# A change to a kernel

A Trainium2 kernel in raw Bass. Each change is traced through the code before it is run; then its result is given, and at the end why.

## The inputs

From the reference program:

~~~python
D_MODEL = 1024
BATCH = 1
SEQ = 1024
DEPTH = 1
CHUNK = 64
PLE_DIM = 256
EPS = 1e-6
A_HEADS = 8
A_HEAD_DIM = 64
A_WIDTH = A_HEADS * A_HEAD_DIM
A_LOOKBACK = 8
A_BAND = A_LOOKBACK + 1
REL_CLIP = 128
N_REL = 2 * REL_CLIP + 1
B_HEADS = 4
B_KEY_DIM = 128
B_VAL_DIM = 128
B_QK_WIDTH = B_HEADS * B_KEY_DIM
B_V_WIDTH = B_HEADS * B_VAL_DIM
CONV_WIDTH = 4
B_CONV_CH = 2 * B_QK_WIDTH + B_V_WIDTH
D_FF = ((8 * D_MODEL // 3 + 255) // 256) * 256
N_BRANCH = 2
SPLIT_A = 3 * A_WIDTH
SPLIT_CONV = SPLIT_A + B_CONV_CH
SPLIT_Z = SPLIT_CONV + B_V_WIDTH
SPLIT_BETA = SPLIT_Z + B_HEADS
SPLIT_DECAY = SPLIT_BETA + B_HEADS
D_IN = SPLIT_DECAY + N_BRANCH * D_MODEL
kernel_name = "hybrid_chunked_attn_gated_deltanet_block"
_drawn_inputs = setup_inputs
def setup_inputs(seed: int = 0) -> dict:
    key = jax.random.key(seed)
    ks = jax.random.split(key, 24)
    f32 = jnp.float32
    def nrm(k, shape, scale):
        return jax.random.normal(k, shape, f32) * scale
    def gain(k, shape):
        return 1.0 + 0.1 * jax.random.normal(k, shape, f32)
    x = jax.random.normal(ks[0], (BATCH, SEQ, D_MODEL), f32)
    p = jax.random.normal(ks[1], (DEPTH, BATCH, SEQ, PLE_DIM), f32)
    g_mix = gain(ks[2], (DEPTH, D_MODEL))
    w_in = nrm(ks[3], (DEPTH, D_MODEL, D_IN), D_MODEL ** -0.5)
    conv_w = nrm(ks[4], (DEPTH, CONV_WIDTH, B_CONV_CH), CONV_WIDTH ** -0.5)
    a_log = jnp.log(jax.random.uniform(ks[5], (DEPTH, B_HEADS), f32, 1.0, 16.0))
    dt = jnp.exp(jax.random.uniform(ks[6], (DEPTH, B_HEADS), f32,
                                    np.log(1e-3), np.log(1e-1)))
    dt_bias = dt + jnp.log(-jnp.expm1(-dt))
    rel_bias = nrm(ks[7], (DEPTH, A_HEADS, N_REL), 0.1)
    w_onorm = gain(ks[8], (DEPTH, B_VAL_DIM))
    w_branch_a = nrm(ks[9], (DEPTH, A_WIDTH, D_MODEL), A_WIDTH ** -0.5)
    w_branch_b = nrm(ks[10], (DEPTH, B_V_WIDTH, D_MODEL), B_V_WIDTH ** -0.5)
    w_out = nrm(ks[11], (DEPTH, D_MODEL, D_MODEL), D_MODEL ** -0.5)
    g_ffn = gain(ks[12], (DEPTH, D_MODEL))
    w_gate_up = nrm(ks[13], (DEPTH, D_MODEL, 2 * D_FF), D_MODEL ** -0.5)
    w_down = nrm(ks[14], (DEPTH, D_FF, D_MODEL), D_FF ** -0.5)
    g_ple = gain(ks[15], (DEPTH, D_MODEL))
    w_ple_gate = nrm(ks[16], (DEPTH, D_MODEL, D_MODEL), D_MODEL ** -0.5)
    w_ple_proj = nrm(ks[17], (DEPTH, PLE_DIM, D_MODEL), PLE_DIM ** -0.5)
    g_final = gain(ks[18], (D_MODEL,))
    return {"x": x, "p": p, "g_mix": g_mix, "w_in": w_in, "conv_w": conv_w,
            "a_log": a_log, "dt_bias": dt_bias, "rel_bias": rel_bias, "w_onorm": w_onorm,
            "w_branch_a": w_branch_a, "w_branch_b": w_branch_b, "w_out": w_out,
            "g_ffn": g_ffn, "w_gate_up": w_gate_up, "w_down": w_down,
            "g_ple": g_ple, "w_ple_gate": w_ple_gate, "w_ple_proj": w_ple_proj,
            "g_final": g_final}
def setup_inputs(seed=0):
    import zlib
    import numpy as np
    out = dict(_drawn_inputs(seed))
    spreads = {}
    factors = {'rel_bias': 8.0, 'g_ple': 3.601}
    for name, (base, spread) in spreads.items():
        noise = np.random.default_rng([zlib.crc32(name.encode()), seed]).standard_normal(out[name].shape)
        drawn = base * np.exp(spread * noise) if base else spread * noise
        out[name] = __import__('jax').numpy.asarray(drawn.astype(out[name].dtype))
    for name, factor in factors.items():
        out[name] = (out[name] * factor).astype(out[name].dtype)
    return out
~~~

## The kernel

This version passes the check below. Parts that the changes do not touch are left out, as marked.

~~~python
import numpy as np
import concourse.bass as bass
from concourse import mybir
from contextlib import ExitStack
S, D, P = 1024, 1024, 128
KT = D // P
HALF = 512
TOK_TILES = S // P
CHUNK = 64
A_HEADS, A_DIM, LOOKBACK, REL_CLIP = 8, 64, 8, 128
PAIRS = A_HEADS // 2
WINDOW = 5 * P
B_HEADS, B_DIM = 4, 128
CONV = 4
D_FF = 2816
GROUPS = D_FF // (2 * P)
EPS = 1e-6
NEG = -1e30
C_IDENT, C_ONES, C_CUM, C_CHUNK, C_MASK, C_LEVEL = 0, 128, 256, 384, 512, 640
LEVELS = (1, 2, 4, 8, 16, 32)
C_EPS = C_LEVEL + 128 * len(LEVELS)
C_QKS = C_EPS + 1
N_CONST = C_QKS + 12
P_GMIX, P_GFFN, P_GPLE, P_GFIN, P_CONV = 0, 8, 16, 24, 32
P_ONORM = P_CONV + 12 * CONV
P_ALOG, P_DTB = P_ONORM + 1, P_ONORM + 5
N_PARAM = P_ONORM + 9
BLK_A, BLK_G, BLK_M = 13, 29, 45
BLK_O = BLK_M + 8
BLK_F = BLK_O + 8
BLK_P = BLK_F + 6 * GROUPS
N_BLK = BLK_P + 2 + 16
JOB_A, JOB_G, JOB_M = BLK_A, BLK_G, BLK_M
JOB_O = JOB_M + 2 * 8
FILL_B = (1, 4, 2) + (2, 2) * 4 + (1, 2) + (1, 1, 1, 2, 1)
FILL_A = (4, 3, 3, 3, 3, 3, 3, 3, 2, 2, 2, 2, 2, 2, 2, 2, 2, 2, 3)
JOB_F = JOB_O + 8
JOB_T = JOB_F + 4 + 12 * (GROUPS - 1)
JOB_P = JOB_T + 8
def ffn_jobs(i):
    if isinstance(i, int) and i == 0:
        return [JOB_F + c for c in range(4)], []
    base = JOB_F + 4 + (i - 1) * 12
    return [base + 3 * c for c in range(4)], [base + 3 * (n // 2) + 1 + n % 2 for n in range(8)]
def ple_block(m):
    return BLK_P + m + (2 if m else 0)
def cuts(counts):
    ends = [sum(counts[:n + 1]) for n in range(len(counts))]
    return list(zip([0] + ends, ends))
def hybrid_block(nc, x_t, p_t, blocks, consts_d, params_d, bias_d, out_t, spill):
    f32, f32r = mybir.dt.float32, mybir.dt.float32r
    ALU, ACT, AX = mybir.AluOpType, mybir.ActivationFunctionType, mybir.AxisListType
    ds = bass.ds
    ctx = ExitStack()
    with ctx:
        BASE = 16512
        K = 1024
        def at(name, shape, dt, offset):
            return nc.alloc_sbuf_tensor_at(name, shape, dt, offset=BASE + offset)
        def sem(name):
            return ctx.enter_context(nc.semaphore(name))
# ... lines 62 to 76 left out
        mixb = at("mixb", [P, 12, S], f32, 96 * K)
        x_sb = at("x_sb", [P, 8, S], f32, 128 * K)
        raw = [at(f"raw{s}", [P, 1024], f32, 160 * K + 4 * K * s) for s in range(2)]
        w_hi = [at(f"w_hi{s}", [P, 8, P], f32r, 168 * K + 8 * K * s) for s in range(2)]
        w_lo = [at(f"w_lo{s}", [P, 8, P], f32r, 172 * K + 8 * K * s) for s in range(2)]
        consts = at("consts", [P, N_CONST], f32, 184 * K)
        params = at("params", [P, N_PARAM], f32, 190 * K)
# ... lines 84 to 87 left out
        def tiny(name, n, dt=f32):
            off[0] += 32
            return at(name, [P, n], dt, off[0] - 32)
# ... lines 91 to 105 left out
        def four(name):
            return at(name, [P, 4, P], f32, next(spot))
# ... lines 108 to 145 left out
        def heads(a):
            return a.unsqueeze(1).to_broadcast([P, 4, P])
        acc = [ctx.enter_context(nc.psum_tensor(f"acc{n}", [P, HALF], f32)) for n in range(2)]
        pair_a = ctx.enter_context(nc.psum_tensor("pair_a", [P, 1024], f32))
        pair_b = ctx.enter_context(nc.psum_tensor("pair_b", [P, 1024], f32))
        one = [ctx.enter_context(nc.psum_tensor(f"one{n}", [P, HALF], f32)) for n in range(2)]
        def bank(n):
            t = (pair_a, pair_a, pair_b, pair_b, one[0], one[1])[n]
            c = (0, HALF, 0, HALF, 0, 0)[n]
            return t[:, c:c + HALF]
        def bank4(n):
            return bank(n).rearrange("p (h i) -> p h i", h=4)
        def sems(names):
            return [sem(n) for n in names.split()]
        bd_rows_made = sem("bd_rows_made")
        params_loaded = sem("params_loaded")
        smalls_loaded, hi_made, lo_made, acc_ready = sems("smalls_loaded hi_made lo_made acc_ready")
        x_loaded = [sem(f"x_loaded{k}") for k in range(8)]
        raw_loaded = [sem(f"raw_loaded{s}") for s in range(2)]
        acc_read = [sem(f"acc_read{s}") for s in range(2)]
        norm_hi, norm_lo, sq_made, sq_added, stat_ready, rstd_ready = sems(
# ... lines 167 to 192 left out
            def __init__(self, reg, step, base):
                self.reg, self.step, self.base = reg, step, base
            def __add__(self, n):
                return Num(self.reg, self.step, self.base + n)
            @property
            def parity(self):
                return self.base % 2
            @property
            def value(self):
                return self.base if self.reg is None else self.reg * self.step + self.base
            @property
            def turn(self):
                return self.base // 2 if self.reg is None else self.reg * (self.step // 2) + self.base // 2
        def num(n):
            return Num(None, 0, n)
        def tile_job(t, c):
            return num(JOB_A + 1 + c + 2 * t) if isinstance(t, int) else Num(t, 2, JOB_A + 1 + c)
        def lin(reg, step, base):
            return base if reg is None else reg * step + base
        def flat(t):
            return t[:, :, :].rearrange("p a b -> p (a b)")
        def half_of(h):
            return slice(h * HALF, (h + 1) * HALF)
        def settle(eng):
            eng.wait_ge(smalls_loaded, 16)
        def split_hi(act, n, dst, free):
            act.wait_ge(raw_loaded[n.parity], (n.turn + 1) * 16)
            if free is not None:
                act.wait_ge(acc_ready, free)
            nc.scalar.activation(dst, raw[n.parity][:, :], ACT.Copy).then_inc(hi_made, 1)
        def split_lo(pool, n, dst, hi):
            pool.wait_ge(hi_made, (n + 1).value)
            nc.gpsimd.tensor_tensor(dst, raw[n.parity][:, :], hi.bitcast(f32), ALU.subtract).then_inc(lo_made, 1)
        def fetch_hi(act, n, free):
            split_hi(act, n, flat(w_hi[n.parity]), free)
        def fetch_lo(pool, n):
            split_lo(pool, n, flat(w_lo[n.parity]), flat(w_hi[n.parity]))
        def fetch_down_hi(act, n, g, free):
            for r in range(2):
                split_hi(act, n + r, dw_hi[g][:, r, :], free)
        def fetch_down_lo(pool, n, g):
            for r in range(2):
                split_lo(pool, n + r, dw_lo[g][:, r, :], dw_hi[g][:, r, :])
        def project(pe, job, w, src, ks, block_no=None, source_wait=None, between=None):
            for half in range(2):
                project_half(pe, job, w, src, ks, half, half, block_no if half == 0 else None,
                             source_wait if half == 0 else None)
                if half == 0 and between is not None:
                    between()
        def project_half(pe, job, w, src, ks, bank_no, half, block_no=None, source_wait=None):
            if block_no is not None:
                pe.wait_ge(lo_made, (block_no + 1).value)
            if not (isinstance(job, int) and job == 0):
                pe.wait_ge(acc_read[bank_no], job)
            for n, (kw, kx) in enumerate(ks):
                if source_wait is not None:
                    source_wait(n)
                for a, b in ((0, 0), (0, 1), (1, 0)):
                    last = nc.tensor.matmul(acc[bank_no][:, :], w[a](kw), src[b][:, kx, half_of(half)],
                                            start=(n == 0 and a == b), stop=(n == len(ks) - 1 and a == 1))
            last.then_inc(acc_ready, 1)
        def fill(pe, jobs, cut):
            for s in range(*cut):
                n, half, k = jobs[s // 16], s % 16 // 8, s % 8
                if s % 16 == 0:
                    pe.wait_ge(lo_made, (n + 1).value)
                if k == 0:
                    pe.wait_ge(acc_read[half], n.value)
                for a, b in ((w_hi, h_hi), (w_hi, h_lo), (w_lo, h_hi)):
                    last = nc.tensor.matmul(acc[half][:, :], a[n.parity][:, k, :], b[:, k, half_of(half)],
                                            start=(k == 0 and b is h_hi and a is w_hi), stop=(k == 7 and a is w_lo))
                if k == 7:
                    last.then_inc(acc_ready, 1)
        def spills(jobs):
            return jobs * 16 + 16
        def stage_out(dve, n, half):
            dve.wait_ge(spilled[n.parity], spills((n + -JOB_A).turn))
            job_done(dve, n.value, half)
            nc.vector.tensor_tensor(stage[n.parity][:, half_of(half)], acc[half][:, :], rstd[:, half_of(half)],
                                    ALU.mult).then_inc(acc_read[half], 1)
        def ring(n):
            return (lambda k: w_hi[n.parity][:, k, :]), (lambda k: w_lo[n.parity][:, k, :])
        def down_w(g, j):
            return (lambda r: dw_hi[g][:, r, j * P:(j + 1) * P]), (lambda r: dw_lo[g][:, r, j * P:(j + 1) * P])
        ALL = [(k, k) for k in range(8)]
        hx, h2x, mgx = (h_hi, h_lo), (h2_hi, h2_lo), (mg_hi, mg_lo)
        def job_done(eng, job, half):
            eng.wait_ge(acc_ready, job * 2 + (half + 1))
        def evacuated(eng, job, half):
            eng.wait_ge(acc_read[half], job + 1)
        def stat_sum(pe, ss):
            for half in range(2):
                last = nc.tensor.matmul(pair_a[:, half_of(half)], ones, ss[:, half_of(half)], start=True, stop=True)
            last.then_inc(stat_ready, 1)
        def stat_rstd(act, n, scratch):
            act.wait_ge(stat_ready, n)
            nc.scalar.activation(scratch[:, :], pair_a[:, :], ACT.Ln, bias=eps_col, scale=1.0 / D)
            act.drain()
            nc.scalar.activation(rstd[:, :], scratch[:, :], ACT.Exp, scale=-0.5).then_inc(rstd_ready, 1)
        def residual_hi(act, job, j, half, gcol, count):
            act.wait_ge(acc_read[half], job + 1)
            nc.scalar.activation(h2_hi[:, j, half_of(half)], x_sb[:, j, half_of(half)], ACT.Copy,
                                 scale=params[:, gcol + j:gcol + j + 1]).then_inc(norm_hi, 1)
            squares(act, j, half, count)
        def squares(act, j, half, count):
            c = count + 2 * j + half
            if c >= 4:
                act.wait_ge(sq_added, c - 3)
            nc.scalar.activation(tmp[c % 4][:, :], x_sb[:, j, half_of(half)], ACT.Square).then_inc(sq_made, 1)
        def residual_lo(dve, j, half, gcol, count):
            dve.wait_ge(norm_hi, count + 2 * j + half + 1)
            nc.vector.scalar_tensor_tensor(h2_lo[:, j, half_of(half)], x_sb[:, j, half_of(half)],
                                           params[:, gcol + j:gcol + j + 1],
                                           h2_hi[:, j, half_of(half)].bitcast(f32), ALU.mult, ALU.subtract
                                           ).then_inc(norm_lo, 1)
        def add_squares(pool, j, half, count):
            c = count + 2 * j + half
            pool.wait_ge(sq_made, c + 1)
            if j == 0:
                nc.gpsimd.tensor_copy(sumsq2[:, half_of(half)], tmp[c % 4][:, :]).then_inc(sq_added, 1)
            else:
                pool.wait_ge(sq_added, c - 1)
                nc.gpsimd.tensor_tensor(sumsq2[:, half_of(half)], sumsq2[:, half_of(half)], tmp[c % 4][:, :],
                                        ALU.add).then_inc(sq_added, 1)
        fill_b, fill_a = cuts(FILL_B), cuts(FILL_A)
        FETCH_STEP = [max(0, [e > 16 * c for s, e in fill_a].index(True)) for c in range(3)]
        HALF_STEP = [[e >= 8 * (h + 1) for s, e in fill_a].index(True) for h in range(6)]
        HALF_PLACE = [[e >= 8 * (h + 1) for s, e in fill_b].index(True) for h in range(4)]
        block = ctx.enter_context(nc.Block())
        @block.sync
        def _(sp):
            sp.dma_start(params[:, :], params_d).then_inc(params_loaded, 16)
            sp.dma_start(raw[0][:, :], blocks[0]).then_inc(raw_loaded[0], 16)
            sp.wait_ge(x_loaded[4], 16)
            sp.dma_start(raw[1][:, :], blocks[1]).then_inc(raw_loaded[1], 16)
            sp.dma_start(consts[:, :], consts_d).then_inc(smalls_loaded, 16)
            def load(i, s):
                sp.wait_ge(lo_made, i * 2 + (s - 1))
                src = blocks[ds(i * 2 + s, 1)].rearrange("a p n -> (a p) n")
                sp.dma_start(raw[s][:, :], src).then_inc(raw_loaded[s], 16)
            def store(n):
                for half in range(2):
                    sp.wait_ge(acc_read[half], (n + 1).value)
                dst = spill[ds((n + -JOB_A).value, 1)].rearrange("a p n -> (a p) n")
                sp.dma_start(dst, stage[n.parity][:, :]).then_inc(spilled[n.parity], 16)
            with sp.Fori(1, (JOB_A + 3) // 2) as i:
                load(i, 0)
                load(i, 1)
            with sp.Fori((JOB_A + 3) // 2, (JOB_M + 3) // 2) as i:
                for s in range(2):
                    load(i, s)
                    store(Num(i, 2, s - 3))
            with sp.Fori((JOB_M + 3) // 2, N_BLK // 2) as i:
                load(i, 0)
                load(i, 1)
            if N_BLK % 2:
                sp.wait_ge(lo_made, N_BLK - 2)
                sp.dma_start(raw[(N_BLK - 1) % 2][:, :], blocks[N_BLK - 1]).then_inc(raw_loaded[(N_BLK - 1) % 2], 16)
            for m in range(16):
                cols = half_of(m // 8)
                sp.wait_ge(out_made, m + 1)
                sp.dma_start(out_t[m % 8, :, cols], out_sb[:, m % 8, cols]).then_inc(out_stored, 16)
            sp.wait_ge(out_stored, 16 * 16)
        @block.gpsimd
        def _(pool):
            g = nc.gpsimd
            fetch_lo(pool, num(0))
            fetch_lo(pool, num(1))
            with pool.Fori(1, 7) as i:
                fetch_lo(pool, Num(i, 2, 0))
                fetch_lo(pool, Num(i, 2, 1))
            fetch_lo(pool, num(BLK_A + 1))
            with pool.Fori(0, TOK_TILES) as t:
                n = Num(t, 2, BLK_A + 1)
                pool.wait_ge(aT_made, t + 1)
                for m in range(5):
                    g.tensor_tensor(aoff[m][:, :, :], aT[:, :, :], heads(level[m + 1]), ALU.mult
                                    ).then_inc(aoff_made, 1)
                fetch_lo(pool, n + 1)
                fetch_lo(pool, n + 2)
            def load(dst, row, ready):
                settle(pool)
                src = spill[row] if isinstance(row, int) else spill[ds(row, 1)].rearrange("a p n -> (a p) n")
                pool.dma_start(dst[:, :], src).then_inc(ready, 16)
            for s in range(2):
                pool.wait_ge(spilled[s], spills(8))
            pool.wait_ge(o_made, 8)
            pool.wait_ge(state_made, 16)
            def load_bias(p):
                if p >= 2:
                    pool.wait_ge(sc_read, 16 * (p - 1))
                for hh in range(2):
                    pool.dma_start(biast[p % 2][hh][:, :], bias_d[2 * p + hh]).then_inc(bias_loaded[p % 2], 16)
            for c, dst in ((2, va), (0, qa[0]), (1, ka[0])):
                load(dst, c, qkv_loaded)
            load_bias(0)
            fetch_lo(pool, num(BLK_G + 2))
            fetch_lo(pool, num(BLK_G + 3))
            for p in range(PAIRS):
                pool.wait_ge(vt_ready, p + 1)
                for c, dst in enumerate((qa[1 - p % 2], ka[1 - p % 2], va)):
                    load(dst, p * 3 + 3 + c, qkv_loaded)
                fetch_lo(pool, num(BLK_G + 4 + 3 * p))
                if p < PAIRS - 1:
                    load_bias(p + 1)
                for c in (1, 2):
                    fetch_lo(pool, num(BLK_G + 4 + 3 * p + c))
            pool.wait_ge(oa_ready, 64)
            load(z_sb[3], 15, z_loaded)
            fetch_lo(pool, num(BLK_M))
            for q in range(2):
                pool.wait_ge(yb_made, 2 * q + 2)
                for c in range(2):
                    load(gate_sb[q][c], 16 + 2 * q + c, gates_loaded[q])
            for s in range(2):
                pool.wait_ge(spilled[s], spills(16))
            def merge(i, ahead):
                for q in range(2):
                    fetch_lo(pool, Num(i, 2, BLK_M + q + 1))
                    if ahead:
                        pool.wait_ge(acc_read[1], i * 4 + (JOB_M + 2 * q + 2))
                        for c in range(2):
                            load(gate_sb[q][c], i * 4 + (20 + 2 * q + c), gates_loaded[q])
            with pool.Fori(0, 3) as i:
                merge(i, True)
            for q in range(2):
                fetch_lo(pool, num(BLK_M + 6 + q + 1))
            for j in range(8):
                fetch_lo(pool, num(BLK_O + j + 1))
                for half in range(2):
                    add_squares(pool, j, half, 0)
            def group(i, reg, gpar, step):
                n = Num(reg, 6 * step, BLK_F + 6 * i)
                for c in range(4):
                    if c < 3:
                        fetch_lo(pool, n + (c + 1))
                    else:
                        fetch_down_lo(pool, n + 4, gpar)
                        fetch_lo(pool, n + 6)
                    if c % 2 == 0:
                        for half in range(2):
                            pool.wait_ge(f_silu, lin(reg, 4 * step, 4 * i + c + half + 1))
                            g.tensor_tensor(tmp[half][:, :], tmp[half][:, :], rstd[:, half_of(half)],
                                            ALU.mult).then_inc(f_scaled, 1)
            group(0, None, 0, 0)
            with pool.Fori(0, 4) as i:
                group(1, i, 1, 2)
                group(2, i, 0, 2)
            group(9, None, 1, 0)
            group(10, None, 0, 0)
            for j in range(8):
                for half in range(2):
                    add_squares(pool, j, half, 16)
            fetch_down_lo(pool, num(BLK_P + 1), 1)
            fetch_lo(pool, num(ple_block(1)))
            for m in range(15):
                if 0 < m < 15:
                    fetch_lo(pool, num(ple_block(m + 1)))
                pool.wait_ge(sq_made, 33 + m)
                half = half_of(m // 8)
                if m % 8 == 0:
                    g.tensor_copy(sumsq2[:, half], tmp[m % 2][:, :]).then_inc(sq_added, 1)
                else:
                    pool.wait_ge(sq_added, 32 + m)
                    g.tensor_tensor(sumsq2[:, half], sumsq2[:, half], tmp[m % 2][:, :], ALU.add).then_inc(sq_added, 1)
        @block.scalar
        def _(act):
            A = nc.scalar.activation
            for k in range(8):
                act.dma_start(x_sb[:, k, :], x_t[k]).then_inc(x_loaded[k], 16)
            act.wait_ge(params_loaded, 16)
            A(neg_a[:, :], params[:, P_ALOG:P_ALOG + 4], ACT.Exp).then_inc(neg_a_made, 1)
            for k in range(8):
                act.wait_ge(x_loaded[k], 16)
                A(h_hi[:, k, :], x_sb[:, k, :], ACT.Copy, scale=params[:, P_GMIX + k:P_GMIX + k + 1]
                  ).then_inc(norm_hi, 1)
                if k == 0:
                    fetch_hi(act, num(0), None)
            fetch_hi(act, num(1), None)
            for k in range(8):
                if k >= 2:
                    act.wait_ge(sq0_added, k - 1)
                A(sq[k % 2][:, :], x_sb[:, k, :], ACT.Square).then_inc(sq0_made, 1)
            act.wait_ge(smalls_loaded, 16)
            stat_rstd(act, 1, lnb)
            def l2_inverse(n):
                idx = n.value
                act.wait_ge(l2_sum, idx + 1)
                A(lnb[:, :], (pair_a, pair_b)[n.parity][:, :], ACT.Ln, bias=eps_col).then_inc(l2_ln, 1)
                act.drain()
                if not (isinstance(idx, int) and idx == 0):
                    act.wait_ge(l2_done, idx)
                A(inv_l2[:, :], lnb[:, :], ACT.Exp, scale=-0.5).then_inc(l2_inv, 1)
            def conv_step(n, sq_job, inverse_prev):
                j = n.value
                fetch_hi(act, n + 2, j * 2 + 2)
                if inverse_prev:
                    l2_inverse(n + -7)
                act.wait_ge(conv_done, j)
                settle(act)
                A(mixb[:, (n + -1).value, :], conv[n.parity][:, :], ACT.Silu).then_inc(silu_done, 1)
                if sq_job:
                    act.drain()
                    A(sqv[(n + -5).parity][:, :], mixb[:, (n + -1).value, :], ACT.Square).then_inc(l2_sq, 1)
            fetch_hi(act, num(2), 2)
            for j in range(1, 6):
                conv_step(num(j), j > 4, False)
                if j == 3:
                    act.wait_ge(bd_scaled, 1)
                    A(sp_a[:, :, :], gates8[:, :, 0:4], ACT.Exp, scale=-1.0)
                    A(sp_b[:, :, :], gates8[:, :, 4:8], ACT.Exp, scale=-1.0)
                    act.drain()
                    A(sp_b[:, :, :], sp_b[:, :, :], ACT.Ln, bias=1.0).then_inc(bd_ln, 1)
            fetch_hi(act, num(8), 7 * 2)
            act.wait_ge(conv_done, 6)
            A(mixb[:, 5, :], conv[0][:, :], ACT.Silu).then_inc(silu_done, 1)
            act.drain()
            act.wait_ge(gc_ready, 1)
            A(gam[:, :], one[1][:, 0:32], ACT.Exp)
            A(neg_gc[:, :], one[1][:, 0:32], ACT.Copy, scale=-1.0).then_inc(gc_read, 1)
            act.wait_ge(gc_made, 1)
            A(kds[:, :], gdiff[:, :], ACT.Exp).then_inc(gc_read, 1)
            A(sqv[1][:, :], mixb[:, 5, :], ACT.Square).then_inc(l2_sq, 1)
            with act.Fori(3, 5) as i:
                conv_step(Num(i, 2, 1), True, True)
                conv_step(Num(i, 2, 2), True, True)
            conv_step(num(11), True, True)
            conv_step(num(12), True, True)
            def tile_in(t):
                tok = ds(t * P, P)
                settle(act)
                A(kn[:, :, :], mixb[:, 4:8, tok], ACT.Copy).then_inc(tiles_in, 1)
                A(vn[:, :, :], mixb[:, 0:4, tok], ACT.Copy).then_inc(tiles_in, 1)
            def tile_gamma(t):
                act.wait_ge(gcb_ready, t + 1)
                A(gamb[:, :, :], bank4(3), ACT.Exp).then_inc(gamb_made, 1)
            def tile_decay(t):
                act.wait_ge(dtmp_made, t + 1)
                settle(act)
                for h in range(4):
                    last = A(decT[:, h, :], dtmp[:, h, :], ACT.Exp, bias=neg_gc[:, ds(t * 4 + h, 1)])
                last.then_inc(dec_made, 1)
            act.wait_ge(l2_done, 4)
            tile_gamma(0)
            tile_in(0)
            tile_decay(0)
            act.drain()
            for n, dst in ((6, lnb), (7, conv[1])):
                act.wait_ge(l2_sum, n + 1)
                A(dst[:, :], (pair_a, pair_b)[n % 2][:, :], ACT.Ln, bias=eps_col).then_inc(l2_ln, 1)
            act.drain()
            act.wait_ge(l2_done, 6)
            A(inv_l2[:, :], lnb[:, :], ACT.Exp, scale=-0.5).then_inc(l2_inv, 1)
            A(conv[1][:, :], conv[1][:, :], ACT.Exp, scale=-0.5).then_inc(l2_inv, 1)
            def tile(t, last_tile):
                tok = ds(t * P, P)
                act.wait_ge(tok_ready, t + 1)
                A(vtok[:, :, :], bank4(4), ACT.Copy).then_inc(vtok_made, 1)
                fetch_hi(act, tile_job(t, 1), tile_job(t, 0).value * 2)
                act.wait_ge(t0_ready, t + 1)
# ... lines 553 to 589 left out
            with act.Fori(0, 2) as i:
                for q in range(2):
                    p = i * 2 + q
                    act.wait_ge(vt_ready, p + 1)
                    A(flat(va_tok), pair_b[:, :], ACT.Copy).then_inc(vt_made, 1)
                    for u in range(19):
                        b, base = u % 2, p * 16
# ... lines 597 to 628 left out
            def sigmoids(q, count):
                act.wait_ge(gates_loaded[q], count)
                for c in range(2):
                    A(gate_sb[q][c][:, :], gate_sb[q][c][:, :], ACT.Sigmoid).then_inc(gate_sig, 1)
            def merge(i, q, ahead=True):
                n, j = Num(None if isinstance(i, int) else i, 2, BLK_M + q + (2 * i if isinstance(i, int) else 0)), i * 2 + q
                fetch_hi(act, n + 1, i * 8 + (2 * JOB_M + 4 * q))
                if ahead:
                    sigmoids(1 - q, i * 32 + (32 + 32 * q))
                for half in range(2):
                    act.wait_ge(merged_made, j * 2 + (half + 1))
                    settle(act)
                    A(mg_hi[:, j, half_of(half)], prod[0][:, half_of(half)], ACT.Copy).then_inc(mg_h, 1)
            sigmoids(0, 32)
            act.wait_ge(yb_l, 4)
            for k in range(4):
                act.dma_start(x_sb[:, k, :], x_t[k]).then_inc(x_loaded[k], 16)
            with act.Fori(0, 3) as i:
                merge(i, 0)
                merge(i, 1)
            merge(3, 0)
            merge(3, 1, False)
            act.wait_ge(acc_read[1], JOB_O)
            for k in range(4, 8):
                act.dma_start(x_sb[:, k, :], x_t[k]).then_inc(x_loaded[k], 16)
            for j in range(8):
                n = BLK_O + j
                fetch_hi(act, num(n + 1), 2 * (JOB_O + j))
                for half in range(2):
                    residual_hi(act, JOB_O + j, j, half, P_GFFN, 0)
            fetch_hi(act, num(BLK_F + 1), 2 * JOB_F)
            stat_rstd(act, 2, sumsq2)
            def group(i, reg, gpar, step):
                n = Num(reg, 6 * step, BLK_F + 6 * i)
                if reg is None:
                    jobs = ffn_jobs(i)[0]
                    before = ffn_jobs(i - 1)[0] if i else [0, 0, 0, JOB_O + 7]
                    down_free = 2 * (ffn_jobs(i - 1)[0][3] + 3) if i > 1 else 2 * JOB_F
                else:
                    jobs = [reg * (12 * step) + v for v in ffn_jobs(i)[0]]
                    before = [None, None, None, reg * (12 * step) + (ffn_jobs(i)[0][0] - 3)]
                    down_free = reg * (24 * step) + 2 * ffn_jobs(i)[0][0]
                for c in range(4):
                    free = before[3] if c == 0 else jobs[c - 1]
                    if c < 3:
                        if i or c:
                            fetch_hi(act, n + (c + 1), (free + 1) * 2)
                    else:
                        fetch_down_hi(act, n + 4, gpar, down_free)
                        fetch_hi(act, n + 6, (free + 1) * 2)
                    for half in range(2):
                        if c % 2 == 0:
                            evacuated(act, jobs[c], half)
                            A(tmp[half][:, :], tmp[half][:, :], ACT.Silu).then_inc(f_silu, 1)
                        else:
                            evacuated(act, jobs[c], half)
                            A(hid_hi[gpar][:, c // 2, half_of(half)], tmp[2 + half][:, :], ACT.Copy
                              ).then_inc(f_hi, 1)
            group(0, None, 0, 0)
            with act.Fori(0, 4) as i:
                group(1, i, 1, 2)
                group(2, i, 0, 2)
            group(9, None, 1, 0)
            group(10, None, 0, 0)
            act.wait_ge(acc_ready, 2 * JOB_T)
            act.dma_start(p_raw[:, :, :], p_t.rearrange("k p n -> p k n")).then_inc(p_loaded, 16)
            for j in range(8):
                for half in range(2):
                    residual_hi(act, JOB_T + j, j, half, P_GPLE, 16)
                if j in (4, 5):
                    split_hi(act, num(BLK_P + j - 3), dw_hi[1][:, j - 4, :], 2 * JOB_T)
                if j == 6:
                    act.wait_ge(p_loaded, 16)
                    for k in range(2):
                        A(hid_hi[1][:, k, :], p_raw[:, k, :], ACT.Copy).then_inc(p_hi, 1)
            stat_rstd(act, 3, sumsq2)
            fetch_hi(act, num(ple_block(1)), 2 * JOB_T)
            def final_rstd(half):
                act.wait_ge(stat_ready, 4 + half)
                A(sumsq2[:, half_of(half)], pair_a[:, half_of(half)], ACT.Ln, bias=eps_col, scale=1.0 / D)
                act.drain()
                A(rstd[:, half_of(half)], sumsq2[:, half_of(half)], ACT.Exp, scale=-0.5).then_inc(rstd_ready, 1)
            for m in range(16):
                if 0 < m < 15:
                    fetch_hi(act, num(ple_block(m + 1)), 2 * (JOB_P + m))
                if m == 10:
                    final_rstd(0)
                act.wait_ge(acc_read[0], JOB_P + m + 1)
                A(tmp[2 + m % 2][:, :], tmp[2 + m % 2][:, :], ACT.Sigmoid).then_inc(pg_sig, 1)
                act.wait_ge(x4_made, m + 1)
                act.wait_ge(sq_added, 31 + m)
                A(tmp[m % 2][:, :], x_sb[:, m % 8, half_of(m // 8)], ACT.Square).then_inc(sq_made, 1)
            final_rstd(1)
        @block.vector
        def _(dve):
            V = nc.vector
            TTs, STT, TS = V.tensor_tensor, V.scalar_tensor_tensor, V.tensor_scalar
            dve.wait_ge(params_loaded, 16)
            V.memset(convin[:, 0:4], 0.0)
            for k in range(8):
                dve.wait_ge(norm_hi, k + 1)
                STT(h_lo[:, k, :], x_sb[:, k, :], params[:, P_GMIX + k:P_GMIX + k + 1],
                    h_hi[:, k, :].bitcast(f32), ALU.mult, ALU.subtract).then_inc(norm_lo, 1)
            dve.wait_ge(smalls_loaded, 16)
            for k in range(8):
                if k:
                    dve.wait_ge(sq0_added, k)
                dve.wait_ge(sq0_made, k + 1)
                if k == 0:
                    V.tensor_copy(sumsq[:, :], sq[0][:, :]).then_inc(sq0_added, 1)
                else:
                    TTs(sumsq[:, :], sumsq[:, :], sq[k % 2][:, :], ALU.add).then_inc(sq0_added, 1)
                if k in (2, 7):
                    job_done(dve, 0, k // 7)
                    V.tensor_copy(bd_rows[:, half_of(k // 7)], acc[k // 7][0:8, :]).then_inc(acc_read[k // 7], 1)
            def l2_scale(idx, job, inverse=inv_l2):
                dve.wait_ge(l2_inv, idx + 1)
                STT(mixb[:, job, :], mixb[:, job, :], consts[:, ds(C_QKS + job, 1)] if not isinstance(job, int)
                    else consts[:, C_QKS + job:C_QKS + job + 1], inverse[:, :], ALU.mult, ALU.mult).then_inc(l2_done, 1)
            def conv_step(n, scale_prev):
                j = n.value
                dve.drain()
                for half in range(2):
                    job_done(dve, j, half)
                    TTs(convin[:, 3 + half * HALF:3 + (half + 1) * HALF], acc[half][:, :], rstd[:, half_of(half)],
                        ALU.mult).then_inc(acc_read[half], 1)
                for w in range(CONV):
                    col = P_CONV + w - CONV + (j * CONV)
                    tap = params[:, col:col + 1] if isinstance(col, int) else params[:, ds(col, 1)]
                    dve.drain()
                    if w == 0:
                        if not (isinstance(j, int) and j < 3):
                            dve.wait_ge(silu_done, (n + -2).value)
                        last = TS(conv[n.parity][:, :], convin[:, 0:S], tap, None, ALU.mult)
                    else:
                        last = STT(conv[n.parity][:, :], convin[:, w:w + S], tap, conv[n.parity][:, :], ALU.mult, ALU.add)
                last.then_inc(conv_done, 1)
                if scale_prev:
                    l2_scale((n + -7).value, (n + -3).value)
            dve.drain()
            dve.wait_ge(rstd_ready, 1)
            TTs(bd_rows[:, :], bd_rows[:, :], rstd[0:8, :], ALU.mult).then_inc(bd_rows_made, 1)
            def column(a, t):
                return a[:, ds(t * 4, 4)].unsqueeze(2).to_broadcast([P, 4, P])
            def tile_log(t):
                TTs(gb[:, :, :], heads(ones), column(g_log, t), ALU.mult).then_inc(gb_made, 1)
            def tile_masked(t):
                dve.wait_ge(gcb_ready, t + 1)
                dve.wait_ge(gamb_made, t + 1)
                TTs(dtmp[:, :, :], bank4(3), heads(decay_mask), ALU.add).then_inc(dtmp_made, 1)
            for j in range(1, 7):
                conv_step(num(j), False)
                if j == 2:
                    dve.drain()
                    dve.wait_ge(bd_ready, 1)
                    V.tensor_copy(gates8[:, :, :], one[0][:, 0:64].rearrange("p (t c) -> p t c", t=8))
                    dve.drain()
                    TTs(gates8[:, :, 4:8], gates8[:, :, 4:8],
                        params[:, P_DTB:P_DTB + 4].unsqueeze(1).to_broadcast([P, 8, 4]), ALU.add)
                    dve.drain()
                    g4 = g_log[:, :].rearrange("p (t c) -> p t c", t=8)
                    b4 = beta[:, :].rearrange("p (t c) -> p t c", t=8)
                    TS(g4, gates8[:, :, 4:8], 0.0, None, ALU.max)
                    TS(b4, gates8[:, :, 4:8], -1.0, None, ALU.mult)
                    dve.drain()
                    TTs(gates8[:, :, 4:8], gates8[:, :, 4:8], b4, ALU.max).then_inc(bd_scaled, 1)
                if j == 4:
                    dve.wait_ge(bd_ln, 1)
                    TS(b4, sp_a[:, :, :], 1.0, None, ALU.add)
                    TTs(g4, g4, sp_b[:, :, :], ALU.add)
                    dve.drain()
                    V.reciprocal(beta[:, :], beta[:, :])
                    dve.wait_ge(neg_a_made, 1)
                    STT(g4, g4, -1.0, neg_a[:, :].unsqueeze(1).to_broadcast([P, 8, 4]), ALU.mult, ALU.mult).then_inc(g_made, 1)
            tile_log(0)
            for s in range(2):
                V.memset(stage[s][:, 0:1], 0.0).then_inc(spilled[s], 16)
            dve.wait_ge(gc_ready, 1)
            dve.wait_ge(gc_read, 1)
            V.tensor_copy(gdiff[:, :], one[1][:, 32:64])
            dve.drain()
            TTs(gdiff[:, :], gdiff[:, :], one[1][:, 0:32], ALU.subtract).then_inc(gc_made, 1)
            with dve.Fori(3, 6) as i:
                conv_step(Num(i, 2, 1), True)
                conv_step(Num(i, 2, 2), True)
            tile_masked(0)
            V.memset(state[0][:, :, :], 0.0).then_inc(state_made, 1)
            stage_out(dve, num(JOB_A), 0)
            l2_scale(6, 10)
            l2_scale(7, 11, conv[1])
            stage_out(dve, num(JOB_A), 1)
            dve.wait_ge(gc_read, 2)
            def tile(t, last_tile):
                jobs = [tile_job(t, c) for c in range(2)]
                tok = ds(t * P, P)
                def stage_ended(*places):
                    for h in range(4):
                        if HALF_PLACE[h] in places:
                            stage_out(dve, jobs[h // 2], h % 2)
# ... lines 828 to 839 left out
                dve.drain()
                TTs(TT[:, :, :], heads(ident), TT[:, :, :], ALU.subtract).then_inc(tt0_made, 1)
                TTs(pT_[:, :, :], bank4(2), decT[:, :, :], ALU.mult)
                dve.wait_ge(tok_ready, t + 1)
# ... lines 844 to 847 left out
                for n in range(5):
                    dve.wait_ge(tn_ready, t * 5 + (n + 1))
                    TTs(T[:, :, :], T[:, :, :], bank4(1), ALU.subtract).then_inc(t_updated, 1)
                    dve.wait_ge(tt_ready, t * 5 + (n + 1))
                    V.tensor_copy(TT[:, :, :], bank4(2)).then_inc(tt_updated, 1)
# ... lines 853 to 884 left out
            with dve.Fori(0, 2) as i:
                for q in range(2):
                    p = i * 2 + q
                    dve.wait_ge(bias_loaded[q], i * 32 + 32)
                    for u in range(19):
# ... lines 890 to 910 left out
                        if u >= 4 and u % 2 == 0:
                            tt = (u - 4) // 2
                            dve.wait_ge(yT_hi, p * 8 + (tt + 1))
                            TTs(ya_lo[:, p, tt * P:(tt + 1) * P], one[1][:, P:2 * P],
                                ya_hi[:, p, tt * P:(tt + 1) * P].bitcast(f32), ALU.subtract).then_inc(yT_lo, 1)
                        for h in range(6):
                            if HALF_STEP[h] == u:
                                stage_out(dve, Num(i, 6, JOB_G + 3 + 3 * q + h // 2), h % 2)
            def gated(c):
                dve.wait_ge(z_silu, c + 1)
                TTs(mixb[:, 8 + c, :], mixb[:, 8 + c, :], z_sb[c][:, :], ALU.mult).then_inc(yb_made, 1)
            def gated_lo(c):
                dve.wait_ge(yb_h, c + 1)
                TTs(yb_lo[:, c, :], mixb[:, 8 + c, :], yb_hi[:, c, :].bitcast(f32), ALU.subtract).then_inc(yb_l, 1)
            gated(0)
            gated(1)
# ... lines 927 to 935 left out
            with dve.Fori(0, 4) as i:
                for q in range(2):
# ... lines 938 to 953 left out
                    for half in range(2):
                        cols = half_of(half)
                        dve.wait_ge(mg_h, j * 2 + (half + 1))
                        TTs(mg_lo[:, j, cols], prod[0][:, cols], mg_hi[:, j, cols].bitcast(f32), ALU.subtract
                            ).then_inc(mg_l, 1)
            def residual(job, j, half):
                job_done(dve, job, half)
                TTs(x_sb[:, j, half_of(half)], x_sb[:, j, half_of(half)], acc[half][:, :], ALU.add
                    ).then_inc(acc_read[half], 1)
            for j in range(8):
                dve.wait_ge(x_loaded[j], 32)
                for half in range(2):
                    residual(JOB_O + j, j, half)
# ... lines 967 to 969 left out
            def group(i, reg, gpar, step):
# ... lines 971 to 973 left out
                for c in range(4):
# ... lines 975 to 985 left out
                    for half in range(2):
                        if c % 2:
                            dve.wait_ge(f_hi, lin(reg, 4 * step, 4 * i + 2 * tile_ + half + 1))
                            TTs(hid_lo[gpar][:, tile_, half_of(half)], tmp[2 + half][:, :],
                                hid_hi[gpar][:, tile_, half_of(half)].bitcast(f32), ALU.subtract).then_inc(f_lo, 1)
                        if downs:
                            residual(downs[2 * c], 2 * c, half)
# ... lines 993 to 1010 left out
            for k in range(2):
                dve.wait_ge(p_hi, k + 1)
                TTs(hid_lo[1][:, k, :], p_raw[:, k, :], hid_hi[1][:, k, :].bitcast(f32), ALU.subtract
                    ).then_inc(p_lo, 1)
            def finish(j, half):
                STT(out_sb[:, j, half_of(half)], x_sb[:, j, half_of(half)], params[:, P_GFIN + j:P_GFIN + j + 1],
                    rstd[:, half_of(half)], ALU.mult, ALU.mult).then_inc(out_made, 1)
            dve.wait_ge(rstd_ready, 3)
            for m in range(16):
# ... lines 1020 to 1029 left out
                dve.drain()
                TTs(x_sb[:, j, half_of(half)], x_sb[:, j, half_of(half)], tmp[2 + m % 2][:, :], ALU.add
                    ).then_inc(x4_made, 1)
            for j in range(5, 8):
# ... lines 1034 to 1038 left out
        def _(pe):
            mm, tr = nc.tensor.matmul, nc.tensor.transpose
            def l2_sums(n):
                idx = n.value
                pe.wait_ge(l2_sq, idx + 1)
                if not (isinstance(idx, int) and idx < 2):
                    pe.wait_ge(l2_ln, idx + -1)
                for half in range(2):
                    last = mm((pair_a, pair_b)[n.parity][:, half_of(half)], ones, sqv[n.parity][:, half_of(half)],
                              start=True, stop=True)
                last.then_inc(l2_sum, 1)
            def sum_x():
                pe.wait_ge(smalls_loaded, 16)
                pe.wait_ge(sq0_added, 8)
                stat_sum(pe, sumsq)
# ... lines 1054 to 1071 left out
            def tile_cumulate(t):
                pe.wait_ge(gb_made, t + 1)
                for h in range(4):
                    last = mm(bank4(3)[:, h, :], gb[:, h, :], cum, start=True, stop=True)
                last.then_inc(gcb_ready, 1)
# ... lines 1077 to 1113 left out
                def turn():
                    for h in range(4):
                        last = tr(bank4(2)[:, h, :], T[:, h, :], ident)
                    last.then_inc(tt_ready, 1)
# ... lines 1118 to 1253 left out
            def residual_in(k, count):
                if k == 7:
                    sum_residual(count)
                pe.wait_ge(norm_lo, count - 8 + 2 * k + 2)
            def final_sum(half):
                pe.wait_ge(sq_added, 40 if half == 0 else 47)
                last = mm(pair_a[:, half_of(half)], ones, sumsq2[:, half_of(half)], start=True, stop=(half == 0))
                if half:
                    pe.wait_ge(sq_made, 48)
                    last = mm(pair_a[:, half_of(half)], ones, tmp[1][:, :], start=False, stop=True)
                last.then_inc(stat_ready, 1)
            def sum_residual(count):
                pe.wait_ge(sq_added, count)
                stat_sum(pe, sumsq2)
# ... lines 1268 to 1287 left out
            pe.wait_ge(f_lo, 4 * GROUPS)
            pe.wait_ge(lo_made, BLK_F + 6 * GROUPS)
            for j in range(8):
                project(pe, JOB_T + j, down_w(0, j), (hid_hi[0], hid_lo[0]), [(0, 0), (1, 1)])
            for m in range(16):
# ... lines 1293 to 1297 left out
                if m == 0:
                    pe.wait_ge(lo_made, BLK_P + 3)
                    pe.wait_ge(p_lo, 2)
                project_half(pe, JOB_P + m, down_w(1, m % 8), (hid_hi[1], hid_lo[1]), [(0, 0), (1, 1)], 1, half)
# ... lines 1302 to 1317 left out
def kernel(**inputs):
# ... lines 1319 to 1324 left out
    def col_blocks(w):
        k, n = w.shape[0] // P, w.shape[1] // P
        return w.reshape(k, P, n, P).transpose(2, 1, 0, 3).reshape(n, P, k * P)
# ... lines 1328 to 1342 left out
    parts += [ple[:1], a["w_ple_proj"][0].reshape(2, P, D), ple[1:], ple]
    blocks = np.concatenate([x.reshape(-1, P, D) for x in parts]).astype(f, copy=False)
    assert blocks.shape[0] == N_BLK
    params = np.zeros((P, N_PARAM), f)
    for c, g in ((P_GMIX, a["g_mix"][0]), (P_GFFN, a["g_ffn"][0]), (P_GPLE, a["g_ple"][0]), (P_GFIN, a["g_final"])):
# ... lines 1348 to 1356 left out
    bias = np.where((chunks >= 0) & (chunks <= LOOKBACK), a["rel_bias"][0][:, idx], f(NEG)).astype(f, copy=False)
    x_t = np.ascontiguousarray(a["x"][0].T).reshape(8, P, S)
    p_t = np.ascontiguousarray(a["p"][0, 0].T).reshape(2, P, S)
    arrays = {"x_t": x_t, "p_t": p_t, "blocks": blocks, "consts": constants(), "params": params, "bias": bias}
    nc = bacc.Bacc("TRN2", target_bir_lowering=False, num_devices=1)
    aps = [nc.dram_tensor(n, v.shape, mybir.dt.float32, kind="ExternalInput").ap() for n, v in arrays.items()]
    aps.append(nc.dram_tensor("out_t", (8, P, S), mybir.dt.float32, kind="ExternalOutput").ap())
    aps.append(nc.dram_tensor("spill", (JOB_M - JOB_A, P, S), mybir.dt.float32, kind="Internal").ap())
# ... lines 1365 to 1368 left out
~~~

## The check

Each version is built for the chip and then run in the instruction-level simulator with its race detector on. The run must end, and the outputs must be finite and agree with the reference within bounds. A version can fail by a data race, a semaphore race, a deadlock, NaN or inf, wrong values, a read of memory that it has not written, or a refusal by the build. The simulator fills memory that was never written with NaN and refuses most reads of bytes that still belong to an earlier tile.

## Change 1, to the kernel above

~~~diff
--- before.py
+++ after.py
@@ -356,7 +356,6 @@
         @block.gpsimd
         def _(pool):
             g = nc.gpsimd
-            fetch_lo(pool, num(0))
             fetch_lo(pool, num(1))
             with pool.Fori(1, 7) as i:
                 fetch_lo(pool, Num(i, 2, 0))
@@ -729,6 +728,9 @@
                 dve.wait_ge(norm_hi, k + 1)
                 STT(h_lo[:, k, :], x_sb[:, k, :], params[:, P_GMIX + k:P_GMIX + k + 1],
                     h_hi[:, k, :].bitcast(f32), ALU.mult, ALU.subtract).then_inc(norm_lo, 1)
+                if k == 0:
+                    dve.wait_ge(hi_made, 1)
+                    TTs(flat(w_lo[0]), raw[0][:, :], flat(w_hi[0]).bitcast(f32), ALU.subtract).then_inc(lo_made, 1)
             dve.wait_ge(smalls_loaded, 16)
             for k in range(8):
                 if k:
~~~

### Trace

1. Hunks, in order.
   - GpSimd block: `fetch_lo(pool, num(0))` goes. It was a wait `hi_made >= 1`, a write of `w_lo[0]` from `raw[0]` and `w_hi[0]`, and `lo_made` +1.
   - Vector block: inside the `k` loop, at `k == 0`, the same wait, subtract and `lo_made` +1 are now issued by VectorE.

2. Is the new operand set legal? `TTs` is `V.tensor_tensor`, bound at the top of the Vector block. The output `flat(w_lo[0])` is [128, 1024] in f32r; the inputs are `raw[0]` and `flat(w_hi[0]).bitcast(f32)`, both [128, 1024] f32 in SBUF. Both inputs start at partition 0, so the quadrant hang that the Trainium skill's VectorE page describes does not arise. Shapes and dtypes are those of `split_lo`. Addresses are apart: `raw[0]` 160K–164K, `w_hi[0]` 168K–172K, `w_lo[0]` 172K–176K. This closes.

3. Can VectorE hang on `hi_made >= 1`? ScalarE issues the `k == 0` copy into `h_hi` (norm_hi 1), then `fetch_hi(act, num(0), None)`, which waits `raw_loaded[0] >= 16` only. SP starts that load second, with no wait before it. VectorE needs `params_loaded` and norm_hi 1. ScalarE's first copies wait for `params_loaded` and `x_loaded`, nothing from VectorE. No cycle here.

4. Are the bytes read by the new instruction written by then? `raw[0]` has landed before ScalarE's split, which reads it, and `hi_made` 1 follows completion of the write of `w_hi[0]`. Both inputs are present. The later `h_lo` rows for k = 1..7 are merely later; their norm_lo counts still rise in VectorE order.

5. Does the count of `lo_made` still add up? Before: blocks 0, 1, 2... each add 1 on GpSimd. After: VectorE adds 1 for block 0, GpSimd adds 1 for block 1, and so on. Totals match, so no wait starves. What differs is who produces each step.

6. Question: is GpSimd's increment for block 1 ordered after VectorE's for block 0? GpSimd now starts with `fetch_lo(pool, num(1))`, which waits `hi_made >= 2`. The second `hi_made` comes from ScalarE's `fetch_hi(act, num(1), None)` after its eight `h_hi` copies. Those copies wait for `x_loaded[k]`; `split_hi` waits `raw_loaded[1] >= 16`; `free` is None, so there is no `acc_ready` wait. SP loads `raw[1]` after `x_loaded[4]`. In that chain no instruction waits on `norm_lo`, `lo_made` or anything else VectorE produces. The two increments are therefore unordered: VectorE's subtract and GpSimd's may finish in either order.

7. Which waits see this? `load(1, 0)` on SP waits `lo_made >= 1*2 + (0-1) = 1` and then overwrites `raw[0]` with block 2. That value 1 was reachable only by block 0's subtract; now GpSimd's block 1 subtract can meet it while VectorE still reads `raw[0]`. `load(1, 1)` waits for 2, which both increments are needed for, because block 2 cannot add before its own raw load. The matmul side waits `(block_no + 1).value` in `project_half`; the call for job 0 is in omitted lines, but if it uses block 0 its wait is also 1, with `w_lo[0]` then possibly unwritten.

8. Could timing close it? VectorE's subtract comes after the first x tile, while GpSimd's comes after all eight copies, so VectorE would usually be first. That is likelihood, not an ordering; engines have their own streams and synchronise only by semaphores, as the Trainium skill's architecture page states. Before the change one queue issued both increments, and the GpSimd queue is strict FIFO, so 1 always stood for block 0. That property went with the removed line.

9. Remaining places. At i = 1 GpSimd writes `w_lo[0]` for block 2 after `hi_made >= 3`, which needs `raw_loaded[0] >= 32` and `acc_ready >= 2`. The raw load rests on the ambiguous value 1, so it adds no firm order against VectorE's first write. From block 2 on, increments are all on GpSimd. Values are right whenever VectorE finishes first.

10. Weighing: operands, counts and progress hold, and on likely timing the numbers are right. The fault is the wait `lo_made >= 1`, which two unordered increments from different engines can satisfy. The race detector should report this as a semaphore race; the overwrite of `raw[0]` under VectorE's read is its data-side consequence and ranks second.

Verdict before the run: it fails with a semaphore race (chance of passing: 8 in 100).

### Result

The version failed with a semaphore race.

~~~text
SemaphoreRace: Pool (I-310) increments semaphore 104:lo_made from 1 to 2 and is not ordered after PE (I-4678)'s wait for it >= 1, which can be met by DVE (I-2449) (incremented it to 1) and also by this update: on hardware the wait may pass after either.
~~~

## Trying a fix

Steps 6 and 7 found this: DVE (I-2449) is the new subtract, Pool (I-310) the one for block 1, PE (I-4678) the `lo_made >= 1` wait. Pool's increment needs an order behind DVE's; one wait before it also protects SP's `load(1, 0)`.

~~~diff
--- before.py
+++ after.py
@@ -357,4 +357,5 @@
         def _(pool):
             g = nc.gpsimd
+            pool.wait_ge(lo_made, 1)
             fetch_lo(pool, num(1))
             with pool.Fori(1, 7) as i:
~~~

GpSimd cannot add its first `lo_made` until VectorE's subtract has completed, so count 1 means block 0 for both PE and SP, and all later increments follow. Totals stay the same. VectorE's path to that subtract needs only `params_loaded`, `norm_hi` and `hi_made`, none of which waits on GpSimd, so no cycle arises. The remaining risk is an ordering hidden in left-out lines, which looks small. Chance of passing: 94 in 100.

The patched version passed the check.

The run confirms that `pool.wait_ge(lo_made, 1)` removes the semaphore race with no deadlock or wrong value in the simulator; the patched version was not run on a chip. The patch cures the fault and keeps block 0's subtract on VectorE. It gives up only the freedom of GpSimd's block 1 subtract to run before or beside VectorE's. No other place to mend shows.

## Why change 1 failed

The settled rule for a wait for at least a count: an increment that it did not count is safe when ordered after the wait, or after the increments that it counted. GpSimd's add had neither order. Before the change, one in-order queue made both adds.

A chip could be harmed: PE could read `w_lo[0]` before it is written, and SP could overwrite `raw[0]` under VectorE's read. How often is not measured.

The trace in hindsight. Step 6 decided it: GpSimd's block 1 waits only on `hi_made >= 2`, which has no VectorE link. The message bears out the PE wait, which step 7 gave as a second site beside SP's `load(1, 0)`.

Step 7's reason about `load(1, 1)` is not enough: "which both increments are needed for, because block 2 cannot add before its own raw load". That load waits for `lo_made >= 1` alone, which GpSimd's block 1 can supply. The claim itself holds by other printed lines: ScalarE's squares loop waits for `sq0_added` before `fetch_hi(act, num(2), 2)`, and VectorE first raises `sq0_added` after its subtract, so block 2's add follows VectorE's. Step 9 is right that the raw load gives no firm order between the two writes of `w_lo[0]`, but it leaves out this chain, which does order them.

Step 7 left the job 0 call open because its lines are omitted; the message settles that PE waits for 1. The overwrite of `raw[0]` was not reported. In the patched version it cannot happen, since a count of 1 can come only from VectorE's finished subtract.

To carry over. When one producer of a counted semaphore moves to another engine, check for each wait value whether another engine's increment can now help to reach it early. Such an increment is safe if it is ordered after the increments that the wait counts, or after the wait itself.
